# A change to a kernel

A Trainium2 kernel in Tile. Each change is traced through the code before it is run; then its result is given, and at the end why.

## The inputs

From the reference program:

~~~python
D_MODEL = 1024
BATCH = 1
SEQ = 512
DEPTH = 1
CHUNK = 64
Q_BLOCK = 128
HEAD_DIM = 64
D_MIX = D_MODEL
SB_HEADS = 8
SB_WIDTH = SB_HEADS * HEAD_DIM
RW_WIDTH = D_MIX - SB_WIDTH
RW_HEADS = RW_WIDTH // HEAD_DIM
DECAY_LORA = 64
AAA_LORA = 64
GATE_LORA = 128
RW_PROJ = 3 * RW_WIDTH + DECAY_LORA + AAA_LORA + GATE_LORA
PROJ_WIDTH = 3 * SB_WIDTH + RW_PROJ
D_FF = 2816
FFN_HALF = 0.5
RMS_EPS = 1e-6
LNX_EPS = 64e-5
kernel_name = "hybrid_stickbreak_rwkv7_macaron"
_drawn_inputs = setup_inputs
def setup_inputs(seed: int = 0) -> dict:
    key = jax.random.key(seed)
    ks = jax.random.split(key, 26)
    L, D = DEPTH, D_MODEL
    f32 = jnp.float32
    def nrm(k, shape, scale):
        return scale * jax.random.normal(k, shape, f32)
    def gain(k, shape):
        return 1.0 + 0.05 * jax.random.normal(k, shape, f32)
    return {
        "x": jax.random.normal(ks[0], (BATCH, SEQ, D), f32),
        "norm_ffn1": gain(ks[1], (L, D)),
        "ffn1_gate": nrm(ks[2], (L, D, D_FF), D ** -0.5),
        "ffn1_up": nrm(ks[3], (L, D, D_FF), D ** -0.5),
        "ffn1_down": nrm(ks[4], (L, D_FF, D), D_FF ** -0.5),
        "norm_mix": gain(ks[5], (L, D)),
        "w_in": nrm(ks[6], (L, D, PROJ_WIDTH), D ** -0.5),
        "sb_q_norm": gain(ks[7], (L, HEAD_DIM)),
        "sb_k_norm": gain(ks[8], (L, HEAD_DIM)),
        "sb_out_norm": gain(ks[9], (L, SB_WIDTH)),
        "rw_mu": jax.random.uniform(ks[10], (L, RW_PROJ), f32),
        "rw_w0": jax.random.uniform(ks[11], (L, RW_WIDTH), f32, minval=-5.0, maxval=-1.0),
        "rw_w2": nrm(ks[12], (L, DECAY_LORA, RW_WIDTH), 0.5 * DECAY_LORA ** -0.5),
        "rw_a0": nrm(ks[13], (L, RW_WIDTH), 0.1),
        "rw_a2": nrm(ks[14], (L, AAA_LORA, RW_WIDTH), 0.5 * AAA_LORA ** -0.5),
        "rw_g2": nrm(ks[15], (L, GATE_LORA, RW_WIDTH), GATE_LORA ** -0.5),
        "rw_k_k": 0.85 + 0.05 * jax.random.normal(ks[16], (L, RW_WIDTH), f32),
        "rw_k_a": gain(ks[17], (L, RW_WIDTH)),
        "rw_r_k": nrm(ks[18], (L, RW_HEADS, HEAD_DIM), 0.1),
        "rw_ln_w": gain(ks[19], (L, RW_WIDTH)),
        "rw_ln_b": nrm(ks[20], (L, RW_WIDTH), 0.01),
        "w_out": nrm(ks[21], (L, D_MIX, D), D_MIX ** -0.5),
        "norm_ffn2": gain(ks[22], (L, D)),
        "ffn2_gate": nrm(ks[23], (L, D, D_FF), D ** -0.5),
        "ffn2_up": nrm(ks[24], (L, D, D_FF), D ** -0.5),
        "ffn2_down": nrm(ks[25], (L, D_FF, D), D_FF ** -0.5),
    }
def setup_inputs(seed=0):
    import zlib
    import numpy as np
    out = dict(_drawn_inputs(seed))
    spreads = {}
    factors = {'sb_q_norm': 4.327,
     'sb_k_norm': 4.67,
     'rw_w2': 6.372,
     'rw_a0': 4.463,
     'rw_k_k': 5.029,
     'rw_k_a': 3.541,
     'rw_ln_w': 4.053,
     'rw_ln_b': 23.277,
     'norm_ffn2': 3.555}
    for name, (base, spread) in spreads.items():
        noise = np.random.default_rng([zlib.crc32(name.encode()), seed]).standard_normal(out[name].shape)
        drawn = base * np.exp(spread * noise) if base else spread * noise
        out[name] = __import__('jax').numpy.asarray(drawn.astype(out[name].dtype))
    for name, factor in factors.items():
        out[name] = (out[name] * factor).astype(out[name].dtype)
    return out
~~~

## The kernel

This version passes the check below.

~~~python
from contextlib import ExitStack
import numpy as np
import concourse.bass as bass
import concourse.tile as tile
from concourse import mybir
F32 = mybir.dt.float32
F32R = mybir.dt.float32r
BF16 = mybir.dt.bfloat16
U32 = mybir.dt.uint32
AF = mybir.ActivationFunctionType
ALU = mybir.AluOpType
MUL, ADD, SUB, MAX, MIN = ALU.mult, ALU.add, ALU.subtract, ALU.max, ALU.min
P = 128
T = 512
D = 1024
DFF = 2816
KD = D // P
NF = DFF // P
CH = 64
NCH = T // CH
SB = 16
NLEV = 2
NBK = 8 * NCH
RMS_EPS = 1e-6
LNX_EPS = 64e-5
KAPPA = float(np.exp(-0.5))
VEC = {}
_off = 0
for _n, _w in (("nf1", 8), ("nmx", 8), ("nf2", 8), ("mu", 14), ("w0", 4), ("a0", 4), ("kk", 4),
               ("ka", 4), ("rk", 4), ("lnw", 4), ("lnb", 4), ("son", 4), ("qn", 1), ("kn", 1)):
    VEC[_n] = _off
    _off += _w
NVEC = _off
CST = {}
_off = 0
for _n, _w in (("ident", 128), ("blk", 128), ("cen", 64), ("i64", 64), ("mA", 128), ("mk", 128), ("d16", 64),
               ("seg", 64)):
    CST[_n] = (_off, _off + _w)
    _off += _w
NCST = _off
def _constants():
    r = np.arange(P)
    r6 = r % CH
    c = np.arange(CH)
    cst = np.zeros((P, NCST), np.float32)
    def put(n, a):
        cst[:, CST[n][0]:CST[n][1]] = a
    put("ident", np.eye(P))
    put("blk", (r[:, None] // CH) == (r[None, :] // CH))
    put("i64", r6[:, None] == c[None, :])
    put("cen", (r6[:, None] == c[None, :]) - 1.0 / CH)
    put("mA", np.concatenate([r6[:, None] < c[None, :], r6[:, None] <= c[None, :]], 1))
    put("mk", r[None, :] >= r[:, None])
    put("d16", (r6[:, None] // SB) == (c[None, :] // SB))
    put("seg", np.broadcast_to(c[None, :] != 0, (P, CH)))
    lev = []
    s = SB
    while s < CH:
        lev.append((r6[:, None] // (2 * s) == c[None, :] // (2 * s))
                   & (r6[:, None] % (2 * s) >= s) & (c[None, :] % (2 * s) < s))
        s *= 2
    return cst, np.concatenate(lev, 1).astype(np.uint32)
def layer(ctx, tc, a, out, dbg=None):
    nc = tc.nc
    pc = ctx.enter_context(tc.tile_pool(name="pc", bufs=1))
    pw = ctx.enter_context(tc.tile_pool(name="pw", bufs=1))
    pb = ctx.enter_context(tc.tile_pool(name="pb", bufs=1))
    pd = ctx.enter_context(tc.tile_pool(name="pd", bufs=1, space=bass.MemoryType.DRAM))
    pp = ctx.enter_context(tc.tile_pool(name="pp", bufs=1, space=bass.MemoryType.PSUM))
    uid = [0]
    def nm(s):
        uid[0] += 1
        return f"{s}_{uid[0]}"
    NB = {"x": 16, "q": 5, "r": 29, "g": 8, "o": 4, "a": 12, "f": 4}
    NM = {"acc": 2, "y": 1, "po": 1, "mr": 2, "ma": 2}
    NW = 3
    def slot(tag, s="t", dt=F32, shape=None):
        return pb.tile(shape or [P, T], dt, tag="s" + tag, name=nm(s), bufs=NB[tag])
    def quad(s, dt=F32):
        return pb.tile([P, 2 * T], dt, tag="sq", name=nm(s), bufs=NB["q"])
    def bank(tag, s, shape=None):
        return pp.tile(shape or [P, T], F32, tag=tag, name=nm(s), bufs=NM[tag])
    def small(shape, s="sm", bufs=4):
        return pc.tile(shape, F32, tag=s, name=nm(s), bufs=bufs)
    def c3(ap, f=CH):
        return ap.rearrange("p (c f) -> p c f", f=f)
    X = [pc.tile([P, T], F32, name=f"x{k}") for k in range(KD)]
    vec = pc.tile([P, NVEC], F32, name="vec")
    cst = pc.tile([P, NCST], F32, name="cst")
    lev = pc.tile([P, NLEV * CH], U32, name="lev")
    ones = pc.tile([P, 1], F32, name="ones")
    nc.vector.memset(ones, 1.0 / D)
    nhalf = pc.tile([P, 4], F32, name="nhalf")
    nc.vector.memset(nhalf, -0.5)
    epsr = pc.tile([P, 1], F32, name="epsr")
    nc.vector.memset(epsr, RMS_EPS)
    epsl = pc.tile([P, 1], F32, name="epsl")
    nc.vector.memset(epsl, LNX_EPS)
    sig_insts = []
    pre = [None]
    def act(out_, in_, func, **kw):
        ins = nc.scalar.activation(out_, in_, func, **kw)
        if func in (AF.Exp, AF.Ln):
            follow(ins, pre[0])
        elif func in (AF.Sigmoid, AF.Tanh):
            sig_insts.append(ins)
        return ins
    def follow(ins, before):
        tc.add_manual_dep(ins.ins, before.ins.name,
                          mybir.DependencyInfo(mybir.DependencyClass.NoSync, mybir.DependencyReason.DATA), reason="act")
    def v(n, j=0):
        return vec[:, VEC[n] + j:VEC[n] + j + 1]
    def cs(n):
        return cst[:, CST[n][0]:CST[n][1]]
    def load_split(src, n, s="w"):
        raw = pw.tile([P, T], F32, tag="raw", name=nm(s), bufs=NW)
        nc.sync.dma_start(raw[:, :n], src)
        hi = pw.tile([P, T], F32R, tag="whi", name=nm(s + "h"), bufs=NW)
        lo = pw.tile([P, T], F32R, tag="wlo", name=nm(s + "l"), bufs=NW)
        nc.scalar.copy(hi[:, :n], raw[:, :n])
        nc.gpsimd.tensor_tensor(lo[:, :n], raw[:, :n], hi[:, :n].bitcast(F32), SUB)
        return hi, lo
    def mm3(ps, lh, ll, rh, rl, start, stop):
        nc.tensor.matmul(ps, lhsT=lh, rhs=rh, start=start, stop=False)
        nc.tensor.matmul(ps, lhsT=lh, rhs=rl, start=False, stop=False)
        nc.tensor.matmul(ps, lhsT=ll, rhs=rh, start=False, stop=stop)
    def split(src, tag, scale=None, s="o"):
        if tag == "q":
            t_ = quad(s, F32R)
            hi, lo = t_[:, 0:T], t_[:, T:2 * T]
        else:
            hi = slot(tag, s + "h", F32R)
            lo = slot(tag, s + "l", F32R)
        if scale is None:
            nc.scalar.copy(hi, src)
            nc.vector.tensor_tensor(lo, src, hi.bitcast(F32), SUB)
        else:
            act(hi, src, AF.Copy, scale=scale)
            nc.vector.scalar_tensor_tensor(lo, src, scale, hi.bitcast(F32), MUL, SUB)
        return hi, lo
    def norm_in(g):
        return [split(X[k], "x", v(g, k), "x") for k in range(KD)]
    def norm_scale(want_e=False):
        tot = None
        for k in range(KD):
            sq = slot("r", "sq")
            act(sq, X[k], AF.Square)
            if tot is None:
                tot = sq
            else:
                (nc.gpsimd if k < KD - 1 else nc.vector).tensor_tensor(tot, tot, sq, ADD)
        ps = bank("mr", "ms")
        for j in range(4):
            nc.tensor.matmul(ps[:, j:j + 1], lhsT=tot[:, j * P:(j + 1) * P], rhs=ones, start=True, stop=True)
        ms = small([P, 4], "ms")
        nc.vector.tensor_scalar(ms, ps[:, 0:4], RMS_EPS, None, ADD)
        rs = small([P, 4], "rs")
        nc.gpsimd.tensor_tensor(rs, ms, nhalf, ALU.pow)
        def spread(src, scale):
            pb_ = bank("mr", "sp")
            for j in range(4):
                nc.tensor.matmul(pb_[:, j * P:(j + 1) * P], lhsT=src[:, j:j + 1].to_broadcast([P, P]),
                                 rhs=cs("ident"), start=True, stop=True)
            S_ = slot("f", "S")
            nc.vector.tensor_scalar(S_, pb_, scale, None, MUL)
            return S_
        S = spread(rs, 1.0)
        E = spread(ms, RMS_EPS) if want_e else None
        return S, rs, E
    def gemm(ps, wsrc, xs):
        n = len(xs)
        for k0 in range(0, n, 4):
            kn = min(4, n - k0)
            wh, wl = load_split(wsrc[:, k0 * P:(k0 + kn) * P], kn * P)
            for k in range(k0, k0 + kn):
                ks = slice((k - k0) * P, (k - k0 + 1) * P)
                mm3(ps, wh[:, ks], wl[:, ks], xs[k][0], xs[k][1], k == 0, k == n - 1)
    def dense(wsrc, xs, s):
        ps = bank("acc", s)
        gemm(ps, wsrc, xs)
        return ps
    def ffn(g, wgu, wd, last):
        xs = norm_in(g)
        S = None
        hid = []
        home = ["q"] * NB["q"] + ["r"] * ((NB["r"] - 2) // 2) + ["o"] * (NB["o"] // 2) + ["g"] * (NB["g"] // 2)
        for f in range(NF):
            pg = dense(wgu[2 * f], xs, "g")
            if S is None:
                S, _, _ = norm_scale()
            pu = dense(wgu[2 * f + 1], xs, "u")
            t = slot("a", "t")
            nc.vector.tensor_tensor(t, pg, S, MUL)
            sg = slot("a", "sg")
            act(sg, t, AF.Silu)
            u = slot("a", "u")
            nc.vector.tensor_tensor(u, pu, S, MUL)
            h = slot("a", "h")
            nc.gpsimd.tensor_tensor(h, sg, u, MUL)
            hid.append(split(h, home[f] if f < len(home) else "a", None, "hd"))
        for m in range(KD):
            ps = dense(wd[m], hid, "dn")
            if last:
                o = slot("a", "out")
                nc.vector.scalar_tensor_tensor(o, ps, 0.5, X[m], MUL, ADD)
                nc.sync.dma_start(out[m], o)
            else:
                nc.vector.scalar_tensor_tensor(X[m], ps, 0.5, X[m], MUL, ADD)
    nc.sync.dma_start(vec, a["vec"])
    for k in range(KD):
        nc.sync.dma_start(X[k], a["xT"][k])
    nc.sync.dma_start(cst, a["cst"])
    nc.sync.dma_start(lev, a["lev"])
    ffn("nf1", a["wgu1"], a["wd1"], False)
    if dbg == "ffn1":
        for k in range(KD):
            nc.sync.dma_start(out[k], X[k])
        return
    w2a2 = slot("g", "w2a2")
    nc.sync.dma_start(w2a2, a["w2a2"])
    g2 = slot("f", "g2")
    nc.sync.dma_start(g2, a["g2"])
    seg = slot("r", "seg")
    nc.gpsimd.tensor_scalar(c3(seg), cs("seg").unsqueeze(1).to_broadcast([P, NCH, CH]), 1.0, None, MUL)
    derived = pc.tile([P, 20], F32, name="derived")
    omu = derived[:, 0:14]
    nc.vector.tensor_scalar(omu, vec[:, VEC["mu"]:VEC["mu"] + 14], -1.0, 1.0, MUL, ADD)
    oka = derived[:, 14:18]
    nc.vector.tensor_scalar(oka, vec[:, VEC["ka"]:VEC["ka"] + 4], -1.0, 1.0, MUL, ADD)
    gq8 = derived[:, 18:19]
    nc.vector.tensor_scalar(gq8, v("qn"), CH ** -0.5, None, MUL)
    ninf = pc.tile([P, P], BF16, name="ninf")
    nc.vector.tensor_scalar(ninf, cs("ident"), -1e30, None, MUL)
    mkb = pc.tile([P, P], BF16, name="mkb")
    nc.vector.tensor_copy(mkb, cs("mk"))
    def eye():
        z = slot("r", "Z")
        nc.gpsimd.tensor_scalar(c3(z), cs("i64").unsqueeze(1).to_broadcast([P, NCH, CH]), 1.0, None, MUL)
        return z
    xs = norm_in("nmx")
    pwa = dense(a["wrw"][12], xs, "wa")
    S, rs, E = norm_scale(True)
    def shifted(ps, mi, tag, s):
        u = slot(tag, s + "u")
        nc.vector.tensor_tensor(u, ps, S, MUL)
        x_ = slot(tag, s)
        act(x_, u, AF.Copy, scale=omu[:, mi:mi + 1])
        nc.vector.scalar_tensor_tensor(x_[:, 1:T], u[:, 0:T - 1], v("mu", mi), x_[:, 1:T], MUL, ADD)
        return x_
    xwa = shifted(pwa, 12, "r", "xwa")
    xg = shifted(dense(a["wrw"][13], xs, "xg"), 13, "r", "xg")
    act(xwa[0:CH], xwa[0:CH], AF.Tanh)
    sgx = slot("f", "sgx")
    act(sgx, xg, AF.Sigmoid)
    Gs, av = [], []
    for j in range(4):
        js = slice(j * P, (j + 1) * P)
        pw_ = bank("mr", "lw")
        nc.tensor.matmul(pw_, lhsT=w2a2[0:CH, js], rhs=xwa[0:CH], start=True, stop=True)
        sw = slot("r", "sw")
        act(sw, pw_, AF.Sigmoid, bias=v("w0", j))
        pa_ = bank("mr", "la")
        nc.tensor.matmul(pa_, lhsT=w2a2[CH:P, js], rhs=xwa[CH:P], start=True, stop=True)
        aj = slot("g", "a")
        act(aj, pa_, AF.Sigmoid, bias=v("a0", j))
        gj = slot("g", "Gs")
        nc.vector.tensor_tensor_scan(gj, seg, sw, 0.0, MUL, ADD)
        Gs.append(gj)
        av.append(aj)
    pre[0] = nc.scalar.preload_act_table_set("natural_log_exp_and_others")
    for ins in sig_insts:
        follow(pre[0], ins)
    rows = (slice(0, CH), slice(CH, P))
    ctxs = {}
    outs = {}
    def rw_dense(j):
        xk = shifted(dense(a["wrw"][4 + j], xs, "k"), 4 + j, "r", "xk")
        sq = slot("r", "ksq")
        act(sq, xk, AF.Square, scale=v("kk", j))
        pn = bank("mr", "kn")
        nc.tensor.matmul(pn, lhsT=cs("blk"), rhs=sq, start=True, stop=True)
        nc.vector.tensor_scalar(sq, pn, 1e-24, None, MAX)
        act(sq, sq, AF.Ln)
        act(sq, sq, AF.Exp, scale=-0.5)
        kn = slot("r", "kkn")
        nc.vector.scalar_tensor_tensor(kn, xk, v("kk", j), sq, MUL, MUL)
        kf = slot("r", "kf")
        nc.vector.tensor_scalar(kf, av[j], v("ka", j), oka[:, j:j + 1], MUL, ADD)
        nc.vector.tensor_tensor(kf, kf, xk, MUL)
        yield
        xr = shifted(dense(a["wrw"][j], xs, "r"), j, "r", "xr")
        Pd = slot("r", "Pd")
        act(Pd, Gs[j], AF.Exp, scale=-KAPPA)
        PC = small([P, NCH], "PC", 4)
        nc.gpsimd.tensor_scalar(PC.unsqueeze(2), c3(Pd)[:, :, CH - 1:CH], 1.0, None, MUL)
        AR = quad("AR")
        ar = c3(AR, P)
        nc.vector.scalar_tensor_tensor(ar[:, :, 1:CH], c3(kn)[:, :, 1:CH], -1.0, c3(Pd)[:, :, 0:CH - 1], MUL, MUL)
        nc.vector.tensor_scalar(ar[:, :, 0:1], c3(kn)[:, :, 0:1], -1.0, None, MUL)
        nc.vector.tensor_tensor(ar[:, :, CH:P], c3(xr), c3(Pd), MUL)
        nc.vector.scalar_tensor_tensor(xr, xr, v("rk", j), kf, MUL, MUL)
        pbn = bank("mr", "bn")
        nc.tensor.matmul(pbn, lhsT=cs("blk"), rhs=xr, start=True, stop=True)
        bv = slot("r", "bv")
        nc.scalar.copy(bv, pbn)
        Pi = slot("r", "Pi")
        act(Pi, Gs[j], AF.Exp, scale=KAPPA)
        BK = quad("BK")
        bk = c3(BK, P)
        nc.vector.tensor_tensor(kn, kn, av[j], MUL)
        for src, q in ((kn, 0), (kf, 1)):
            for p, eng in ((0, nc.vector), (1, nc.gpsimd)):
                o_ = slice(CH * (q ^ p), CH * (q ^ p) + CH)
                eng.tensor_tensor(bk[rows[p], :, o_], c3(src[rows[p]]), c3(Pi[rows[p]]), MUL)
        yield
        xv = shifted(dense(a["wrw"][8 + j], xs, "v"), 8 + j, "r", "xv")
        nc.vector.tensor_tensor(bv, bv, xv, MUL)
        UV = [slot("r", "UV") for _ in range(2)]
        pt = bank("mr", "tV")
        for c in range(NCH):
            cc = slice(c * CH, (c + 1) * CH)
            for p in range(2):
                nc.tensor.matmul(pt[rows[1 - p], cc], lhsT=xv[rows[p], cc], rhs=cs("cen")[rows[p]],
                                 start=True, stop=True)
        for p in range(2):
            nc.scalar.copy(UV[p][rows[1 - p]], pt[rows[1 - p]])
        ctxs[j] = dict(PC=PC, AR=AR, BK=BK, bv=bv, UV=UV)
        yield
    def rw_inverse(j):
        AR, BK, UV = (ctxs[j][n] for n in ("AR", "BK", "UV"))
        ar, bk = c3(AR, P), c3(BK, P)
        Aa = [slot("r", "Aa") for _ in range(2)]
        Ar = [slot("r", "Ar") for _ in range(2)]
        for h in range(2):
            hs = slice(4 * h, 4 * h + 4)
            for p in range(2):
                pa = bank("mr", "A")
                for c in range(4 * h, 4 * h + 4):
                    cp = slice((c % 4) * P, (c % 4 + 1) * P)
                    nc.tensor.matmul(pa[:, cp], lhsT=bk[rows[p], c], rhs=ar[rows[p], c], start=True, stop=True)
                for dst, o_ in ((Aa, slice(0, CH)), (Ar, slice(CH, P))):
                    nc.vector.tensor_tensor(c3(dst[p])[:, hs], c3(pa, P)[:, :, o_],
                                            cs("mA")[:, o_].unsqueeze(1).to_broadcast([P, 4, CH]), MUL)
            yield 2.5
        da = pd.tile([2, CH, NCH, CH], F32, name=nm("da"))
        G = slot("r", "G")
        Lb = G[0:NBK, 0:256]
        for p in range(2):
            nc.sync.dma_start(da[p], c3(Aa[p])[rows[p]])
        for p in range(2):
            for b in range(4):
                sl = slice(SB * b, SB * b + SB)
                r0 = (4 * p + b) * NCH
                nc.sync.dma_start(G[r0:r0 + NCH, 0:256].rearrange("c (s t) -> c s t", t=SB),
                                  da[p, sl, :, sl].rearrange("s c t -> c s t"))
        BKT = []
        for p in range(2):
            pt = bank("mr", "tB")
            for c in range(NCH):
                nc.tensor.transpose(pt[:, c * CH:(c + 1) * CH], bk[rows[p], c], cs("i64")[rows[p]])
            d = slot("r", "BKT")
            nc.scalar.copy(d, pt)
            BKT.append(d)
        pw0 = bank("mr", "W0")
        for c in range(NCH):
            cc = slice(c * CH, (c + 1) * CH)
            for p in range(2):
                o = rows[1 - p]
                nc.tensor.matmul(pw0[rows[p], cc], lhsT=Aa[p][o, cc], rhs=UV[p][o, cc], start=True, stop=True)
        W0 = slot("r", "W0")
        nc.scalar.copy(W0, pw0)
        yield 8
        H = slot("r", "H")
        Xb = c3(H[0:NBK, 0:256], SB)
        nc.gpsimd.memset(H[0:NBK, 0:256], 0.0)
        nc.gpsimd.memset(H[0:NBK, 0:256:SB + 1], 1.0)
        for i in range(1, SB):
            tmp = G[0:NBK, 256:256 + i * i].rearrange("c (k s) -> c k s", s=i)
            nc.vector.tensor_tensor(tmp, Lb[:, i:i + SB * i:SB].unsqueeze(1).to_broadcast([NBK, i, i]),
                                    Xb[:, 0:i, 0:i].rearrange("c s k -> c k s"), MUL)
            nc.vector.tensor_reduce(Xb[:, i:i + 1, 0:i].rearrange("c s k -> c (s k)"), tmp, mybir.AxisListType.X, ADD)
        nc.vector.tensor_copy(c3(H[0:NBK, 256:512], SB), Xb.rearrange("c i k -> c k i"))
        db = pd.tile([NBK, 2, SB, SB], F32, name=nm("db"))
        nc.sync.dma_start(db.rearrange("n f i k -> n (f i k)"), H[0:NBK])
        for q in range(8):
            for f in range(2):
                nc.sync.dma_start(G[SB * q:SB * q + SB, f * P:(f + 1) * P].rearrange("i (c k) -> i c k", k=SB),
                                  db[NCH * q:NCH * q + NCH, f].rearrange("c i k -> i c k"))
        yield 12
        d16 = cs("d16").rearrange("p (b k) -> p b k", k=SB).unsqueeze(1).to_broadcast([P, NCH, 4, SB])
        X2 = []
        for f in range(2):
            x_ = slot("r", "X")
            nc.gpsimd.tensor_tensor(x_.rearrange("p (c b k) -> p c b k", b=4, k=SB),
                                    c3(G[:, f * P:(f + 1) * P], SB).unsqueeze(2).to_broadcast([P, NCH, 4, SB]),
                                    d16, MUL)
            X2.append(x_)
        Xm, XT = X2
        def prod(l, r):
            ps = bank("mr", "inv")
            for c in range(NCH):
                cc = slice(c * CH, (c + 1) * CH)
                for p in range(2):
                    l_ = l[p] if isinstance(l, list) else l
                    nc.tensor.matmul(ps[rows[p], cc], lhsT=l_[rows[p], cc], rhs=r[rows[p], cc], start=True, stop=True)
            return ps
        for i in range(NLEV):
            ps = prod(Aa, Xm)
            Z = eye()
            nc.vector.copy_predicated(c3(Z), lev[:, i * CH:(i + 1) * CH].unsqueeze(1).to_broadcast([P, NCH, CH]),
                                      c3(ps))
            if i < NLEV - 1:
                psx = prod(XT, Z)
                Xm = slot("r", "X")
                nc.scalar.copy(Xm, psx)
            pst = prod(Z, XT)
            XT = slot("r", "XT")
            nc.scalar.copy(XT, pst)
            yield 6
        ctxs[j].update(Ar=Ar, BKT=BKT, W0=W0, XT=XT)
    def rw_chain(j):
        js = slice(j * P, (j + 1) * P)
        PC, AR, bv, UV, Ar, BKT, W0, XT = (ctxs[j][n] for n in ("PC", "AR", "bv", "UV", "Ar", "BKT", "W0", "XT"))
        py = bank("y", "y")
        Sm = None
        for c in range(NCH):
            cc = slice(c * CH, (c + 1) * CH)
            a_ = slice(c * P, c * P + CH)
            r_ = slice(c * P + CH, (c + 1) * P)
            W = W0[:, cc]
            if c:
                pw_ = bank("mr", "W", [P, CH])
                for p in range(2):
                    nc.tensor.matmul(pw_[rows[p]], lhsT=AR[rows[p], a_], rhs=Sm[rows[p]], start=True, stop=True)
                W = small([P, CH], "W", 3)
                nc.vector.tensor_tensor(W, pw_, W0[:, cc], ADD)
            pu = bank("mr", "U", [P, CH])
            for p in range(2):
                nc.tensor.matmul(pu[rows[p]], lhsT=XT[rows[p], cc], rhs=W[rows[p]], start=True, stop=True)
            for p in range(2):
                nc.vector.tensor_copy(UV[p][rows[p], cc], pu[rows[p]])
            Sn = None
            if c < NCH - 1:
                pS = bank("mr", "S", [P, CH])
                for p in range(2):
                    nc.tensor.matmul(pS[rows[p]], lhsT=BKT[p][:, cc], rhs=UV[p][:, cc], start=True, stop=True)
                Sn = small([P, CH], "S", 3)
                pcs = PC[:, c:c + 1]
                if c:
                    SP = small([P, CH], "SP", 3)
                    nc.vector.tensor_scalar(SP, Sm, pcs, None, MUL)
                    nc.vector.scalar_tensor_tensor(Sn, pS, pcs, SP, MUL, ADD)
                else:
                    nc.vector.tensor_scalar(Sn, pS, pcs, None, MUL)
                for p in range(2):
                    nc.tensor.matmul(py[rows[p], cc], lhsT=Sm[rows[p]], rhs=AR[rows[p], r_], start=True,
                                     stop=False) if c else None
            elif c:
                for p in range(2):
                    nc.tensor.matmul(py[rows[p], cc], lhsT=Sm[rows[p]], rhs=AR[rows[p], r_], start=True, stop=False)
            for p in range(2):
                nc.tensor.matmul(py[rows[p], cc], lhsT=UV[p][:, cc], rhs=Ar[p][:, cc], start=c == 0, stop=True)
            Sm = Sn
            yield 4
        yr = slot("r", "yr")
        act(yr, py, AF.Square)
        pv = bank("mr", "var")
        nc.tensor.matmul(pv, lhsT=cs("blk"), rhs=yr, start=True, stop=True)
        act(yr, pv, AF.Ln, scale=1.0 / CH, bias=epsl)
        act(yr, yr, AF.Exp, scale=-0.5)
        nc.vector.scalar_tensor_tensor(yr, py, v("lnw", j), yr, MUL, MUL)
        nc.vector.scalar_tensor_tensor(yr, yr, v("lnb", j), bv, ADD, ADD)
        pg = bank("mr", "g")
        nc.tensor.matmul(pg, lhsT=g2[:, js], rhs=sgx, start=True, stop=True)
        o = slot("g", "orw")
        nc.vector.tensor_tensor(o, pg, yr, MUL)
        outs[4 + j] = o
        yield 5
    Vt = []
    def values():
        for half in range(2):
            ps2 = [bank("acc", "sv") for _ in range(2)]
            for k in range(KD):
                wh, wl = load_split(a["wv"][k], T, "wv")
                for i in range(2):
                    ts_ = slice((2 * half + i) * P, (2 * half + i + 1) * P)
                    mm3(ps2[i], xs[k][0][:, ts_], xs[k][1][:, ts_], wh, wl, k == 0, k == KD - 1)
            for i in range(2):
                tt = 2 * half + i
                Vt.append(slot("a", "Vt"))
                act(Vt[tt], ps2[i], AF.Copy, scale=rs[:, tt:tt + 1])
            yield
    def qknorm(ps, gain, s):
        rn = slot("a", s + "rn")
        act(rn, ps, AF.Square, scale=CH ** -0.5)
        pm = bank("ma", s + "m")
        nc.tensor.matmul(pm, lhsT=cs("blk"), rhs=rn, start=True, stop=True)
        nc.vector.tensor_tensor(rn, pm, E, ADD)
        act(rn, rn, AF.Ln)
        act(rn, rn, AF.Exp, scale=-0.5)
        nc.vector.scalar_tensor_tensor(rn, ps, gain, rn, MUL, MUL)
        return rn
    def att_dense(j):
        qh = qknorm(dense(a["wqk"][j], xs, "q"), gq8, "q")
        yield
        kh = qknorm(dense(a["wqk"][4 + j], xs, "k"), v("kn"), "k")
        ctxs["q", j] = qh, kh
        yield
    def att_core(j):
        qh, kh = ctxs["q", j]
        po = bank("po", "o")
        for i in range(4):
            L = (i + 1) * P
            for p in range(2):
                pz = bank("ma", "z")
                nc.tensor.matmul(pz[:, 0:L], lhsT=qh[rows[p], i * P:L], rhs=kh[rows[p], 0:L], start=True, stop=False)
                nc.tensor.matmul(pz[:, i * P:L], lhsT=ninf, rhs=mkb, start=False, stop=True)
                l = slot("a", "l")
                act(l[:, 0:L], pz[:, 0:L], AF.Abs)
                act(l[:, 0:L], l[:, 0:L], AF.Exp, scale=-1.0)
                act(l[:, 0:L], l[:, 0:L], AF.Ln, bias=1.0)
                r = slot("a", "r")
                nc.vector.tensor_scalar(r[:, 0:L], pz[:, 0:L], 0.0, None, MAX)
                nc.vector.tensor_tensor_scan(l[:, 0:L][:, ::-1], r[:, 0:L][:, ::-1], l[:, 0:L][:, ::-1], 0.0, ADD, ADD)
                nc.vector.tensor_tensor(r[:, 0:L], pz[:, 0:L], l[:, 0:L], SUB)
                pt = bank("ma", "wT")
                for b in range(i + 1):
                    nc.tensor.transpose(pt[:, b * P:(b + 1) * P], r[:, b * P:(b + 1) * P], cs("ident"))
                at = slot("a", "at")
                act(at[:, 0:L], pt[:, 0:L], AF.Exp)
                hd = 2 * j + p
                for b in range(i + 1):
                    nc.tensor.matmul(po[rows[p], i * P:L], lhsT=Vt[b][:, hd * CH:(hd + 1) * CH],
                                     rhs=at[:, b * P:(b + 1) * P], start=b == 0, stop=b == i)
                yield 3 + 0.5 * i
        rn = slot("a", "orn")
        act(rn, po, AF.Square, scale=CH ** -0.5)
        pm = bank("ma", "om")
        nc.tensor.matmul(pm, lhsT=cs("blk"), rhs=rn, start=True, stop=True)
        act(rn, pm, AF.Ln, bias=epsr)
        act(rn, rn, AF.Exp, scale=-0.5)
        o = slot("g", "osb")
        nc.vector.scalar_tensor_tensor(o, po, v("son", j), rn, MUL, MUL)
        outs[j] = o
        yield 4
    def project(j):
        if dbg == "mix":
            for k in (j, 4 + j):
                nc.sync.dma_start(out[k], outs[k])
            return
        o2 = [split(outs[4 + j], "o", None, "or"), split(outs[j], "o", None, "os")]
        for q in range(4):
            wh, wl = load_split(a["wo"][4 * j + q], T, "wo")
            for mm in range(2):
                m = 2 * q + mm
                ps = bank("acc", "wo")
                for e in range(2):
                    ks = slice((2 * mm + e) * P, (2 * mm + e + 1) * P)
                    mm3(ps, wh[:, ks], wl[:, ks], o2[e][0], o2[e][1], e == 0, e == 1)
                nc.vector.tensor_tensor(X[m], ps, X[m], ADD)
                yield 1.5
    STRETCH = 1.5
    todo = [
        ("A0", rw_dense(0), [], 5.2), ("A1", rw_dense(1), ["A0"], 5.2),
        ("V", values(), ["A1"], 10.4), ("Q0", att_dense(0), ["V"], 5.2), ("A2", rw_dense(2), ["Q0", "I1"], 5.2),
        ("Q1", att_dense(1), ["A2"], 5.2), ("A3", rw_dense(3), ["Q1", "I2"], 5.2), ("Q2", att_dense(2), ["A3"], 5.2),
        ("Q3", att_dense(3), ["Q2"], 5.2),
        ("I0", rw_inverse(0), ["A0"], None), ("I1", rw_inverse(1), ["A1", "I0"], None),
        ("I2", rw_inverse(2), ["A2", "I1"], None), ("I3", rw_inverse(3), ["A3", "I2"], None),
        ("C0", rw_chain(0), ["I0"], None), ("C1", rw_chain(1), ["I1", "C0"], None),
        ("C2", rw_chain(2), ["I2", "C1"], None), ("C3", rw_chain(3), ["I3", "C2"], None),
        ("T0", att_core(0), ["Q0"], None), ("T1", att_core(1), ["Q1", "T0"], None),
        ("T2", att_core(2), ["Q2", "T1"], None), ("T3", att_core(3), ["Q3", "T2"], None),
        ("P0", project(0), ["T0", "C0"], None), ("P1", project(1), ["T1", "C1", "P0"], None),
        ("P2", project(2), ["T2", "C2", "P1"], None), ("P3", project(3), ["T3", "C3", "P2"], None),
    ]
    ended = {}
    clock = {}
    while todo:
        best = None
        for i, (n, g, need, d) in enumerate(todo):
            if all(x in ended for x in need):
                t_ = clock.setdefault(n, max([ended[x] for x in need], default=0.0))
                if best is None or t_ < best[0]:
                    best = (t_, i)
        n, g, need, d = todo[best[1]]
        w = next(g, "end")
        if w == "end":
            ended[n] = clock[n]
            todo.pop(best[1])
        else:
            clock[n] += (d or w) * STRETCH if d else w
    if dbg == "mix":
        return
    ffn("nf2", a["wgu2"], a["wd2"], True)
def _tiles(w, pad=None):
    k, n = w.shape
    return np.ascontiguousarray(w.reshape(k // P, P, n // P, P).transpose(2, 1, 0, 3).reshape(n // P, P, k))
def host_arrays(inp):
    i = {k: np.asarray(x)[0] for k, x in inp.items()}
    def cols(x):
        return np.asarray(x).reshape(-1, P).T
    def gu(g, u):
        t = np.stack([_tiles(g), _tiles(u)], 1)
        return np.ascontiguousarray(t.reshape(2 * NF, P, D))
    d = {}
    d["xT"] = np.ascontiguousarray(i["x"].T).reshape(KD, P, T)
    d["vec"] = np.ascontiguousarray(np.concatenate(
        [cols(i[n]) for n in ("norm_ffn1", "norm_mix", "norm_ffn2", "rw_mu", "rw_w0", "rw_a0", "rw_k_k", "rw_k_a",
                              "rw_r_k", "rw_ln_w", "rw_ln_b", "sb_out_norm")]
        + [cols(np.concatenate([i[n], i[n]])) for n in ("sb_q_norm", "sb_k_norm")], 1))
    d["cst"], d["lev"] = _constants()
    d["wgu1"] = gu(i["ffn1_gate"], i["ffn1_up"])
    d["wgu2"] = gu(i["ffn2_gate"], i["ffn2_up"])
    d["wd1"] = _tiles(i["ffn1_down"])
    d["wd2"] = _tiles(i["ffn2_down"])
    w = i["w_in"]
    d["wqk"] = _tiles(w[:, 0:1024])
    d["wv"] = np.ascontiguousarray(w[:, 1024:1536]).reshape(KD, P, T)
    d["wrw"] = _tiles(w[:, 1536:])
    w = i["w_out"].reshape(2, 4, P, 4, 2, P)[::-1]
    d["wo"] = np.ascontiguousarray(w.transpose(1, 3, 2, 4, 0, 5)).reshape(16, P, T)
    d["w2a2"] = np.ascontiguousarray(np.concatenate([i["rw_w2"], i["rw_a2"]], 0))
    d["g2"] = np.ascontiguousarray(i["rw_g2"])
    return d
def build(d, dbg=None):
    import concourse.bacc as bacc
    nc = bacc.Bacc("TRN2", target_bir_lowering=False, num_devices=1)
    a = {n: nc.dram_tensor(n, x.shape, mybir.dt.from_np(x.dtype), kind="ExternalInput").ap() for n, x in d.items()}
    out = nc.dram_tensor("out", (KD, P, T), F32, kind="ExternalOutput").ap()
    with tile.TileContext(nc) as tc, ExitStack() as ctx:
        layer(ctx, tc, a, out, dbg)
    return nc
def kernel(**inputs):
    from concourse.bass_utils import run_bass_kernel_spmd
    d = host_arrays(inputs)
    nc = build(d)
    r = run_bass_kernel_spmd(nc, [d], core_ids=[0])
    o = np.asarray(r.results[0]["out"]).reshape(D, T)
    return np.ascontiguousarray(o.T).reshape(1, T, D)
~~~

## The check

Each version is built for the chip and then run in the instruction-level simulator with its race detector on. The run must end, and the outputs must be finite and agree with the reference within bounds. A version can fail by a data race, a semaphore race, a deadlock, NaN or inf, wrong values, a read of memory that it has not written, or a refusal by the build. The simulator fills memory that was never written with NaN and refuses most reads of bytes that still belong to an earlier tile. Tile gives a tile its slot at its first write; tiles of one tag take their slots in the order in which the code first writes them, while other ready work may be reordered; a deadlock over slots is found when the kernel is built.

## Change 1, to the kernel above

~~~diff
--- before.py
+++ after.py
@@ -71,8 +71,8 @@
     def nm(s):
         uid[0] += 1
         return f"{s}_{uid[0]}"
-    NB = {"x": 16, "q": 5, "r": 29, "g": 8, "o": 4, "a": 12, "f": 4}
-    NM = {"acc": 2, "y": 1, "po": 1, "mr": 2, "ma": 2}
+    NB = {"x": 16, "q": 5, "r": 13, "i": 14, "c": 1, "v": 4, "k": 4, "g": 8, "o": 4, "a": 5, "f": 4}
+    NM = {"acc": 3, "y": 1, "mc": 1, "ma": 3}
     NW = 3
     def slot(tag, s="t", dt=F32, shape=None):
         return pb.tile(shape or [P, T], dt, tag="s" + tag, name=nm(s), bufs=NB[tag])
@@ -149,7 +149,7 @@
                 tot = sq
             else:
                 (nc.gpsimd if k < KD - 1 else nc.vector).tensor_tensor(tot, tot, sq, ADD)
-        ps = bank("mr", "ms")
+        ps = bank("mc", "ms")
         for j in range(4):
             nc.tensor.matmul(ps[:, j:j + 1], lhsT=tot[:, j * P:(j + 1) * P], rhs=ones, start=True, stop=True)
         ms = small([P, 4], "ms")
@@ -157,7 +157,7 @@
         rs = small([P, 4], "rs")
         nc.gpsimd.tensor_tensor(rs, ms, nhalf, ALU.pow)
         def spread(src, scale):
-            pb_ = bank("mr", "sp")
+            pb_ = bank("mc", "sp")
             for j in range(4):
                 nc.tensor.matmul(pb_[:, j * P:(j + 1) * P], lhsT=src[:, j:j + 1].to_broadcast([P, P]),
                                  rhs=cs("ident"), start=True, stop=True)
@@ -183,7 +183,7 @@
         xs = norm_in(g)
         S = None
         hid = []
-        home = ["q"] * NB["q"] + ["r"] * ((NB["r"] - 2) // 2) + ["o"] * (NB["o"] // 2) + ["g"] * (NB["g"] // 2)
+        home = [t_ for t_, n_ in (("q", 5), ("i", 8), ("r", 6), ("k", 2), ("v", 2)) for _ in range(n_)]
         for f in range(NF):
             pg = dense(wgu[2 * f], xs, "g")
             if S is None:
@@ -234,7 +234,7 @@
     mkb = pc.tile([P, P], BF16, name="mkb")
     nc.vector.tensor_copy(mkb, cs("mk"))
     def eye():
-        z = slot("r", "Z")
+        z = slot("i", "Z")
         nc.gpsimd.tensor_scalar(c3(z), cs("i64").unsqueeze(1).to_broadcast([P, NCH, CH]), 1.0, None, MUL)
         return z
     xs = norm_in("nmx")
@@ -255,11 +255,11 @@
     Gs, av = [], []
     for j in range(4):
         js = slice(j * P, (j + 1) * P)
-        pw_ = bank("mr", "lw")
+        pw_ = bank("mc", "lw")
         nc.tensor.matmul(pw_, lhsT=w2a2[0:CH, js], rhs=xwa[0:CH], start=True, stop=True)
         sw = slot("r", "sw")
         act(sw, pw_, AF.Sigmoid, bias=v("w0", j))
-        pa_ = bank("mr", "la")
+        pa_ = bank("mc", "la")
         nc.tensor.matmul(pa_, lhsT=w2a2[CH:P, js], rhs=xwa[CH:P], start=True, stop=True)
         aj = slot("g", "a")
         act(aj, pa_, AF.Sigmoid, bias=v("a0", j))
@@ -273,11 +273,13 @@
     rows = (slice(0, CH), slice(CH, P))
     ctxs = {}
     outs = {}
-    def rw_dense(j):
-        xk = shifted(dense(a["wrw"][4 + j], xs, "k"), 4 + j, "r", "xk")
+    def item_k(j):
+        ps = dense(a["wrw"][4 + j], xs, "k")
+        yield
+        xk = shifted(ps, 4 + j, "r", "xk")
         sq = slot("r", "ksq")
         act(sq, xk, AF.Square, scale=v("kk", j))
-        pn = bank("mr", "kn")
+        pn = bank("acc", "kn")
         nc.tensor.matmul(pn, lhsT=cs("blk"), rhs=sq, start=True, stop=True)
         nc.vector.tensor_scalar(sq, pn, 1e-24, None, MAX)
         act(sq, sq, AF.Ln)
@@ -287,8 +289,12 @@
         kf = slot("r", "kf")
         nc.vector.tensor_scalar(kf, av[j], v("ka", j), oka[:, j:j + 1], MUL, ADD)
         nc.vector.tensor_tensor(kf, kf, xk, MUL)
-        yield
-        xr = shifted(dense(a["wrw"][j], xs, "r"), j, "r", "xr")
+        ctxs[j] = dict(kn=kn, kf=kf)
+    def item_r(j):
+        ps = dense(a["wrw"][j], xs, "r")
+        yield
+        kn, kf = ctxs[j]["kn"], ctxs[j]["kf"]
+        xr = shifted(ps, j, "r", "xr")
         Pd = slot("r", "Pd")
         act(Pd, Gs[j], AF.Exp, scale=-KAPPA)
         PC = small([P, NCH], "PC", 4)
@@ -299,7 +305,7 @@
         nc.vector.tensor_scalar(ar[:, :, 0:1], c3(kn)[:, :, 0:1], -1.0, None, MUL)
         nc.vector.tensor_tensor(ar[:, :, CH:P], c3(xr), c3(Pd), MUL)
         nc.vector.scalar_tensor_tensor(xr, xr, v("rk", j), kf, MUL, MUL)
-        pbn = bank("mr", "bn")
+        pbn = bank("acc", "bn")
         nc.tensor.matmul(pbn, lhsT=cs("blk"), rhs=xr, start=True, stop=True)
         bv = slot("r", "bv")
         nc.scalar.copy(bv, pbn)
@@ -312,11 +318,15 @@
             for p, eng in ((0, nc.vector), (1, nc.gpsimd)):
                 o_ = slice(CH * (q ^ p), CH * (q ^ p) + CH)
                 eng.tensor_tensor(bk[rows[p], :, o_], c3(src[rows[p]]), c3(Pi[rows[p]]), MUL)
-        yield
-        xv = shifted(dense(a["wrw"][8 + j], xs, "v"), 8 + j, "r", "xv")
+        ctxs[j].update(PC=PC, AR=AR, BK=BK, bv=bv)
+    def item_v(j):
+        ps = dense(a["wrw"][8 + j], xs, "v")
+        yield
+        bv = ctxs[j]["bv"]
+        xv = shifted(ps, 8 + j, "r", "xv")
         nc.vector.tensor_tensor(bv, bv, xv, MUL)
         UV = [slot("r", "UV") for _ in range(2)]
-        pt = bank("mr", "tV")
+        pt = bank("acc", "tV")
         for c in range(NCH):
             cc = slice(c * CH, (c + 1) * CH)
             for p in range(2):
@@ -324,26 +334,25 @@
                                  start=True, stop=True)
         for p in range(2):
             nc.scalar.copy(UV[p][rows[1 - p]], pt[rows[1 - p]])
-        ctxs[j] = dict(PC=PC, AR=AR, BK=BK, bv=bv, UV=UV)
-        yield
-    def rw_inverse(j):
+        ctxs[j]["UV"] = UV
+    def item_a(j):
+        yield
         AR, BK, UV = (ctxs[j][n] for n in ("AR", "BK", "UV"))
         ar, bk = c3(AR, P), c3(BK, P)
-        Aa = [slot("r", "Aa") for _ in range(2)]
-        Ar = [slot("r", "Ar") for _ in range(2)]
+        Aa = [slot("i", "Aa") for _ in range(2)]
+        Ar = [slot("i", "Ar") for _ in range(2)]
         for h in range(2):
             hs = slice(4 * h, 4 * h + 4)
             for p in range(2):
-                pa = bank("mr", "A")
+                pa = bank("acc", "A")
                 for c in range(4 * h, 4 * h + 4):
                     cp = slice((c % 4) * P, (c % 4 + 1) * P)
                     nc.tensor.matmul(pa[:, cp], lhsT=bk[rows[p], c], rhs=ar[rows[p], c], start=True, stop=True)
                 for dst, o_ in ((Aa, slice(0, CH)), (Ar, slice(CH, P))):
                     nc.vector.tensor_tensor(c3(dst[p])[:, hs], c3(pa, P)[:, :, o_],
                                             cs("mA")[:, o_].unsqueeze(1).to_broadcast([P, 4, CH]), MUL)
-            yield 2.5
         da = pd.tile([2, CH, NCH, CH], F32, name=nm("da"))
-        G = slot("r", "G")
+        G = slot("i", "G")
         Lb = G[0:NBK, 0:256]
         for p in range(2):
             nc.sync.dma_start(da[p], c3(Aa[p])[rows[p]])
@@ -355,22 +364,21 @@
                                   da[p, sl, :, sl].rearrange("s c t -> c s t"))
         BKT = []
         for p in range(2):
-            pt = bank("mr", "tB")
+            pt = bank("acc", "tB")
             for c in range(NCH):
                 nc.tensor.transpose(pt[:, c * CH:(c + 1) * CH], bk[rows[p], c], cs("i64")[rows[p]])
-            d = slot("r", "BKT")
+            d = slot("i", "BKT")
             nc.scalar.copy(d, pt)
             BKT.append(d)
-        pw0 = bank("mr", "W0")
+        pw0 = bank("acc", "W0")
         for c in range(NCH):
             cc = slice(c * CH, (c + 1) * CH)
             for p in range(2):
                 o = rows[1 - p]
                 nc.tensor.matmul(pw0[rows[p], cc], lhsT=Aa[p][o, cc], rhs=UV[p][o, cc], start=True, stop=True)
-        W0 = slot("r", "W0")
+        W0 = slot("i", "W0")
         nc.scalar.copy(W0, pw0)
-        yield 8
-        H = slot("r", "H")
+        H = slot("i", "H")
         Xb = c3(H[0:NBK, 0:256], SB)
         nc.gpsimd.memset(H[0:NBK, 0:256], 0.0)
         nc.gpsimd.memset(H[0:NBK, 0:256:SB + 1], 1.0)
@@ -386,18 +394,21 @@
             for f in range(2):
                 nc.sync.dma_start(G[SB * q:SB * q + SB, f * P:(f + 1) * P].rearrange("i (c k) -> i c k", k=SB),
                                   db[NCH * q:NCH * q + NCH, f].rearrange("c i k -> i c k"))
-        yield 12
+        ctxs[j].update(Aa=Aa, Ar=Ar, BKT=BKT, W0=W0, G=G)
+    def item_i(j):
+        yield
+        Aa, G = ctxs[j]["Aa"], ctxs[j]["G"]
         d16 = cs("d16").rearrange("p (b k) -> p b k", k=SB).unsqueeze(1).to_broadcast([P, NCH, 4, SB])
         X2 = []
         for f in range(2):
-            x_ = slot("r", "X")
+            x_ = slot("i", "X")
             nc.gpsimd.tensor_tensor(x_.rearrange("p (c b k) -> p c b k", b=4, k=SB),
                                     c3(G[:, f * P:(f + 1) * P], SB).unsqueeze(2).to_broadcast([P, NCH, 4, SB]),
                                     d16, MUL)
             X2.append(x_)
         Xm, XT = X2
         def prod(l, r):
-            ps = bank("mr", "inv")
+            ps = bank("acc", "inv")
             for c in range(NCH):
                 cc = slice(c * CH, (c + 1) * CH)
                 for p in range(2):
@@ -411,13 +422,12 @@
                                       c3(ps))
             if i < NLEV - 1:
                 psx = prod(XT, Z)
-                Xm = slot("r", "X")
+                Xm = slot("i", "X")
                 nc.scalar.copy(Xm, psx)
             pst = prod(Z, XT)
-            XT = slot("r", "XT")
+            XT = slot("i", "XT")
             nc.scalar.copy(XT, pst)
-            yield 6
-        ctxs[j].update(Ar=Ar, BKT=BKT, W0=W0, XT=XT)
+        ctxs[j]["XT"] = XT
     def rw_chain(j):
         js = slice(j * P, (j + 1) * P)
         PC, AR, bv, UV, Ar, BKT, W0, XT = (ctxs[j][n] for n in ("PC", "AR", "bv", "UV", "Ar", "BKT", "W0", "XT"))
@@ -429,19 +439,19 @@
             r_ = slice(c * P + CH, (c + 1) * P)
             W = W0[:, cc]
             if c:
-                pw_ = bank("mr", "W", [P, CH])
+                pw_ = bank("mc", "W", [P, CH])
                 for p in range(2):
                     nc.tensor.matmul(pw_[rows[p]], lhsT=AR[rows[p], a_], rhs=Sm[rows[p]], start=True, stop=True)
                 W = small([P, CH], "W", 3)
                 nc.vector.tensor_tensor(W, pw_, W0[:, cc], ADD)
-            pu = bank("mr", "U", [P, CH])
+            pu = bank("mc", "U", [P, CH])
             for p in range(2):
                 nc.tensor.matmul(pu[rows[p]], lhsT=XT[rows[p], cc], rhs=W[rows[p]], start=True, stop=True)
             for p in range(2):
                 nc.vector.tensor_copy(UV[p][rows[p], cc], pu[rows[p]])
             Sn = None
             if c < NCH - 1:
-                pS = bank("mr", "S", [P, CH])
+                pS = bank("mc", "S", [P, CH])
                 for p in range(2):
                     nc.tensor.matmul(pS[rows[p]], lhsT=BKT[p][:, cc], rhs=UV[p][:, cc], start=True, stop=True)
                 Sn = small([P, CH], "S", 3)
@@ -461,54 +471,49 @@
             for p in range(2):
                 nc.tensor.matmul(py[rows[p], cc], lhsT=UV[p][:, cc], rhs=Ar[p][:, cc], start=c == 0, stop=True)
             Sm = Sn
-            yield 4
-        yr = slot("r", "yr")
+            yield 3
+        yr = slot("c", "yr")
         act(yr, py, AF.Square)
-        pv = bank("mr", "var")
+        pv = bank("mc", "var")
         nc.tensor.matmul(pv, lhsT=cs("blk"), rhs=yr, start=True, stop=True)
         act(yr, pv, AF.Ln, scale=1.0 / CH, bias=epsl)
         act(yr, yr, AF.Exp, scale=-0.5)
         nc.vector.scalar_tensor_tensor(yr, py, v("lnw", j), yr, MUL, MUL)
         nc.vector.scalar_tensor_tensor(yr, yr, v("lnb", j), bv, ADD, ADD)
-        pg = bank("mr", "g")
+        pg = bank("mc", "g")
         nc.tensor.matmul(pg, lhsT=g2[:, js], rhs=sgx, start=True, stop=True)
         o = slot("g", "orw")
         nc.vector.tensor_tensor(o, pg, yr, MUL)
         outs[4 + j] = o
         yield 5
     Vt = []
-    def values():
-        for half in range(2):
-            ps2 = [bank("acc", "sv") for _ in range(2)]
-            for k in range(KD):
-                wh, wl = load_split(a["wv"][k], T, "wv")
-                for i in range(2):
-                    ts_ = slice((2 * half + i) * P, (2 * half + i + 1) * P)
-                    mm3(ps2[i], xs[k][0][:, ts_], xs[k][1][:, ts_], wh, wl, k == 0, k == KD - 1)
+    def item_sv(half):
+        ps2 = [bank("acc", "sv") for _ in range(2)]
+        for k in range(KD):
+            wh, wl = load_split(a["wv"][k], T, "wv")
             for i in range(2):
-                tt = 2 * half + i
-                Vt.append(slot("a", "Vt"))
-                act(Vt[tt], ps2[i], AF.Copy, scale=rs[:, tt:tt + 1])
-            yield
-    def qknorm(ps, gain, s):
-        rn = slot("a", s + "rn")
+                ts_ = slice((2 * half + i) * P, (2 * half + i + 1) * P)
+                mm3(ps2[i], xs[k][0][:, ts_], xs[k][1][:, ts_], wh, wl, k == 0, k == KD - 1)
+        yield
+        for i in range(2):
+            tt = 2 * half + i
+            Vt.append(slot("v", "Vt"))
+            act(Vt[tt], ps2[i], AF.Copy, scale=rs[:, tt:tt + 1])
+    def item_qk(j, e):
+        ps = dense(a["wqk"][4 * e + j], xs, "qk"[e])
+        yield
+        rn = slot("k", "rn")
         act(rn, ps, AF.Square, scale=CH ** -0.5)
-        pm = bank("ma", s + "m")
+        pm = bank("acc", "qm")
         nc.tensor.matmul(pm, lhsT=cs("blk"), rhs=rn, start=True, stop=True)
         nc.vector.tensor_tensor(rn, pm, E, ADD)
         act(rn, rn, AF.Ln)
         act(rn, rn, AF.Exp, scale=-0.5)
-        nc.vector.scalar_tensor_tensor(rn, ps, gain, rn, MUL, MUL)
-        return rn
-    def att_dense(j):
-        qh = qknorm(dense(a["wqk"][j], xs, "q"), gq8, "q")
-        yield
-        kh = qknorm(dense(a["wqk"][4 + j], xs, "k"), v("kn"), "k")
-        ctxs["q", j] = qh, kh
-        yield
+        nc.vector.scalar_tensor_tensor(rn, ps, v("kn") if e else gq8, rn, MUL, MUL)
+        ctxs["qk", j, e] = rn
     def att_core(j):
-        qh, kh = ctxs["q", j]
-        po = bank("po", "o")
+        qh, kh = ctxs["qk", j, 0], ctxs["qk", j, 1]
+        po = bank("ma", "o")
         for i in range(4):
             L = (i + 1) * P
             for p in range(2):
@@ -543,7 +548,8 @@
         nc.vector.scalar_tensor_tensor(o, po, v("son", j), rn, MUL, MUL)
         outs[j] = o
         yield 4
-    def project(j):
+    def item_p(j):
+        yield
         if dbg == "mix":
             for k in (j, 4 + j):
                 nc.sync.dma_start(out[k], outs[k])
@@ -558,38 +564,61 @@
                     ks = slice((2 * mm + e) * P, (2 * mm + e + 1) * P)
                     mm3(ps, wh[:, ks], wl[:, ks], o2[e][0], o2[e][1], e == 0, e == 1)
                 nc.vector.tensor_tensor(X[m], ps, X[m], ADD)
-                yield 1.5
     STRETCH = 1.5
-    todo = [
-        ("A0", rw_dense(0), [], 5.2), ("A1", rw_dense(1), ["A0"], 5.2),
-        ("V", values(), ["A1"], 10.4), ("Q0", att_dense(0), ["V"], 5.2), ("A2", rw_dense(2), ["Q0", "I1"], 5.2),
-        ("Q1", att_dense(1), ["A2"], 5.2), ("A3", rw_dense(3), ["Q1", "I2"], 5.2), ("Q2", att_dense(2), ["A3"], 5.2),
-        ("Q3", att_dense(3), ["Q2"], 5.2),
-        ("I0", rw_inverse(0), ["A0"], None), ("I1", rw_inverse(1), ["A1", "I0"], None),
-        ("I2", rw_inverse(2), ["A2", "I1"], None), ("I3", rw_inverse(3), ["A3", "I2"], None),
-        ("C0", rw_chain(0), ["I0"], None), ("C1", rw_chain(1), ["I1", "C0"], None),
-        ("C2", rw_chain(2), ["I2", "C1"], None), ("C3", rw_chain(3), ["I3", "C2"], None),
-        ("T0", att_core(0), ["Q0"], None), ("T1", att_core(1), ["Q1", "T0"], None),
-        ("T2", att_core(2), ["Q2", "T1"], None), ("T3", att_core(3), ["Q3", "T2"], None),
-        ("P0", project(0), ["T0", "C0"], None), ("P1", project(1), ["T1", "C1", "P0"], None),
-        ("P2", project(2), ["T2", "C2", "P1"], None), ("P3", project(3), ["T3", "C3", "P2"], None),
-    ]
-    ended = {}
-    clock = {}
-    while todo:
-        best = None
-        for i, (n, g, need, d) in enumerate(todo):
-            if all(x in ended for x in need):
-                t_ = clock.setdefault(n, max([ended[x] for x in need], default=0.0))
-                if best is None or t_ < best[0]:
-                    best = (t_, i)
-        n, g, need, d = todo[best[1]]
-        w = next(g, "end")
-        if w == "end":
-            ended[n] = clock[n]
-            todo.pop(best[1])
+    K, R, V, A, I, Q, PR = item_k, item_r, item_v, item_a, item_i, item_qk, item_p
+    stream = [
+        (K, (0,)), (R, (0,)), (V, (0,)), (item_sv, (0,)), (A, (0,)), (item_sv, (1,)), (Q, (0, 0)), (Q, (0, 1)), (I, (0,)),
+        (K, (1,)), (R, (1,)), (V, (1,)), (Q, (1, 0)), (A, (1,)), (Q, (1, 1)), (K, (2,)), (R, (2,)), (I, (1,)),
+        (V, (2,)), (PR, (0,)), (A, (2,)), (Q, (2, 0)), (Q, (2, 1)), (K, (3,)), (I, (2,)), (R, (3,)),
+        (V, (3,)), (PR, (1,)), (A, (3,)), (Q, (3, 0)), (Q, (3, 1)), (I, (3,)), (PR, (2,)), (PR, (3,))]
+    cost = {K: 6.5, R: 6.5, V: 6, A: 5, I: 4, Q: 6.5, PR: 11, item_sv: 10.5}
+    done = {}
+    now = {"D": 0.0, "C": 0.0, "T": 0.0}
+    pend = None
+    pos = 0
+    side = {"C": [(("C", j), rw_chain(j), (I, j)) for j in range(4)],
+            "T": [(("T", j), att_core(j), (Q, j, 1)) for j in range(4)]}
+    def dense_step():
+        nonlocal pend, pos
+        if pos == len(stream):
+            it = None
         else:
-            clock[n] += (d or w) * STRETCH if d else w
+            f, args = stream[pos]
+            it = (f(*args), (f, *args))
+            pos += 1
+            next(it[0])
+            now["D"] += cost[f] * STRETCH
+        if pend:
+            for _ in pend[0]:
+                pass
+            done[pend[1]] = now["D"]
+        pend = it
+    def ready(q):
+        return bool(side[q]) and side[q][0][2] in done
+    while pos < len(stream) or pend or side["C"] or side["T"]:
+        for q in "CT":
+            if ready(q) and side[q][0][0] not in now:
+                now[side[q][0][0]] = 1
+                now[q] = max(now[q], done[side[q][0][2]])
+        opts = [(now[q], q) for q in "CT" if ready(q)]
+        dn = pos < len(stream) or pend
+        if dn:
+            need = []
+            if pos < len(stream) and stream[pos][0] is PR:
+                j = stream[pos][1][0]
+                need = [q for q in "CT" if (q, j) not in done]
+            if not need:
+                opts.append((now["D"], "D"))
+        q = min(opts)[1]
+        if q == "D":
+            dense_step()
+        else:
+            w = next(side[q][0][1], "end")
+            if w == "end":
+                done[side[q][0][0]] = now[q]
+                side[q].pop(0)
+            else:
+                now[q] += w
     if dbg == "mix":
         return
     ffn("nf2", a["wgu2"], a["wd2"], True)
~~~

### Trace

1. The hunks, in order.
   - NB: r 29 to 13, a 12 to 5, new tags i 14, c 1, v 4, k 4. NM: acc 3, y 1, mc 1, ma 3; mr and po are gone.
   - `norm_scale` and `spread`: mr to mc.
   - `ffn`: `home` is rebuilt from pairs (q 5, i 8, r 6, k 2, v 2).
   - `eye`: r to i. The lora products use mc.
   - `rw_dense` is cut into `item_k`, `item_r`, `item_v`, with state in `ctxs[j]` and helper banks in acc.
   - `rw_inverse` is cut into `item_a` and `item_i`, with tiles in tag i and banks in acc.
   - `rw_chain`: banks in mc, `yr` in c, yield 3.
   - `values` becomes `item_sv`, `att_dense` becomes `item_qk` (tags v and k). `po` moves to ma. `project` becomes `item_p`.
   - The scheduler becomes one dense stream with a one-item lag, plus side queues C and T.

2. Space. In units of 2 KiB per partition, old: 16 + 2·5 + 29 + 8 + 4 + 12 + 4 = 83. New: 16 + 10 + 13 + 14 + 1 + 4 + 4 + 8 + 4 + 5 + 4 = 83. The totals are equal, so SBUF does not grow. PSUM, old: 2+1+1+2+2 = 8 banks. New: 3+1+1+3 = 8, exactly the 8 banks that the Trainium skill's PSUM page gives. Space closes.

3. Names. Does any `bank("mr"` or `bank("po"` remain? `norm_scale`, the lora loop, the items, the inverse, the chain and attention all use mc, acc, y or ma in the after version. `NB["i"]`, `NB["c"]`, `NB["v"]` and `NB["k"]` exist. No key is missing.

4. `ffn` slots. The line is `home = [t_ for t_, n_ in (("q", 5), ("i", 8), ("r", 6), ("k", 2), ("v", 2)) for _ in range(n_)]`, 23 entries for NF = 22. Each f runs `hid.append(split(h, home[f], ...))`. Outside q, `split` writes two tiles: `hi = slot(tag, ...)` and `lo = slot(tag, ...)`.
   - f = 0..4: q, one quad each, 5 of 5 slots.
   - f = 5..12: i, eight entries, 16 tiles.
   - f = 13..18: r, 12 tiles of 13.
   - f = 19, 20: k, 4 of 4.
   - f = 21: v, 2 of 4.

   Tag i has `bufs=NB["i"]` = 14. Entries f = 5..11 take 14 tiles, so f = 12 asks for tiles 15 and 16.

5. Can tile 15 get a slot before it is needed? A slot of i returns only after the last reader of the tile in it. The readers of `hid` are in `for m in range(KD): ps = dense(wd[m], hid, "dn")`, and each m reads all 22 pairs. The last read of hid[5] is in m = 7. The group for m = 0 runs k = 0..21 in the code's order and includes hid[12], whose `hi` is tile 15 of i. The Trainium skill's TensorE page says that matmuls start and complete in program order, so the m = 7 reads follow the m = 0 read of hid[12].

   The cycle is: the write of hid[12] hi needs a slot of i; that slot needs the m = 7 products; those follow m = 0; and m = 0 needs hid[12]. Even without queue order, the banks close it: acc has three banks, and m = 7 can only take one after earlier groups have finished, each of which needs hid[12].

6. Could i hold fewer live tiles? Every `hid` pair is kept in the list and read in every m, and no i tile is used in `ffn` otherwise. In the first `ffn`, `eye`, `item_a` and `item_i` have not been traced yet, so they supply no early release either. Fourteen slots against sixteen simultaneously live tiles holds for both `ffn` calls. The before version's list took q 5, r 13 pairs (26 of 29), o 2 pairs of 4 tiles, then g 2 of its 4 pairs to reach 22 entries, so each tag stayed within its bufs. With seven for i the new list would sum to exactly 22 and also fit; the printed eight does not.

7. Remaining tags in `ffn`. Tag r first holds the `sq` tiles of `norm_scale`: eight are written, all released once summed or multiplied by `ones`, before 12 hidden tiles take slots. Tag a has 5 slots and each f uses t, sg, u, h, all released in the chain. mc with one bank: ms is read by `tensor_scalar`, then `spread` reuses it. None of these locks.

8. acc in the mix. `item_sv(0)` holds 2 banks while V(0)'s `ps` is pending, 3 in all. V's tail then reads `ps` in `shifted` before `pt` asks for a bank, so that bank frees first. `item_sv(1)` with A(0) pending: 2 held, one bank rotates through the `pa`, `tB` and `W0` tiles. `item_sv(1)` pending with Q(0,0): 3 held, and the tail of sv needs no new bank. These places are live.

9. Handed-over state. `item_r` reads `ctxs[j]["kn"]` after its yield. `dense_step` starts the new item up to its yield, then drains the pending one, so K's tail has stored `kn` and `kf` before R's tail runs. `item_a` reads AR, BK and UV after its yield, when V's tail has run. `item_i` reads G and Aa likewise, several items after A. `PR` waits until `("C", j)` and `("T", j)` are in `done`. Names resolve in order at trace time.

10. Ranking. The overcommitted tag i in the first `ffn` is certain on every schedule and comes before any mix code. It surfaces when Tile schedules at build, as a cycle over slots, with no bytes read wrongly first. The tight tags of the mix come later and do not change the outcome. The forecast is a deadlock at hid[12] of the first `ffn`.

Verdict before the run: it deadlocks (chance of passing: 2 in 100).

### Result

The version deadlocked.

~~~text
DeadlockException: Deadlock detected!
Tile hdh_283_1279 (needed by I-1281, InstTensorCopy from kernel.py::135) is waiting for a slot of tag 'si' of pool 'pb' (bufs=14); all of that tag's slots are held by hdh_143_677, hdh_163_763, hdh_183_849, hdh_203_935, hdh_223_1021, hdh_243_1107, hdh_263_1193, hdl_144_678, hdl_164_764, hdl_184_850, hdl_204_936, hdl_224_1022, hdl_244_1108, hdl_264_1194.
Tile wh_486_2164 (needed by I-2166, InstTensorCopy from kernel.py::120) is waiting for a slot of tag 'whi' of pool 'pw' (bufs=3); all of that tag's slots are held by wh_476_2114, wh_479_2132, wh_482_2150.
Tile w_494_2216 (needed by I-2217, InstDMACopy from kernel.py::117) is waiting for a slot of tag 'raw' of pool 'pw' (bufs=3); all of that tag's slots are held by w_485_2162, w_488_2180, w_491_2198.
If the tiles on a line above must be live at the same time, raise bufs= for their tag or give some of them another tag.
  line 666, in kernel: nc = build(d)
  line 660, in build: with tile.TileContext(nc) as tc, ExitStack() as ctx:
~~~

## Trying a fix

Steps 4 and 5 found it: hdh_283_1279 is the hi tile of f = 12, and the seven hdh and seven hdl holders fill bufs=14 of 'si'. The waits on 'whi' and 'raw' are blocked weight loads behind it. Only ("i", 8) is at fault; seven keeps 22 homes.

~~~diff
--- before.py
+++ after.py
@@ -184,5 +184,5 @@
         S = None
         hid = []
-        home = [t_ for t_, n_ in (("q", 5), ("i", 8), ("r", 6), ("k", 2), ("v", 2)) for _ in range(n_)]
+        home = [t_ for t_, n_ in (("q", 5), ("i", 7), ("r", 6), ("k", 2), ("v", 2)) for _ in range(n_)]
         for f in range(NF):
             pg = dense(wgu[2 * f], xs, "g")
~~~

Both calls of ffn now hold 5 quads and 14, 12, 4 and 4 tiles in i, r, k and v, each within its bufs, and space is unchanged. A fault hidden in the mix is the risk: A(1) would need 15 tiles of i if chain 0 still held six, but its clock ends at 131.75, before the A(1) tail at 138.75. Chain 1 reads its last i tiles at 204, before 207, so a pass is likely. Chance of passing: 92 in 100.

The patched version passed the check.

The run confirms that seven entries for `i` close the deadlock in both `ffn` calls, and that the tight tags of the mix hide no second fault for this check; the patched version was not run on a chip. The patch cures the fault by lowering the demand to 14 tiles. It adds no ordering and gives up nothing of the split into items. No other printed place needs the same mending.

## Why change 1 failed

Tiles of one tag that are live together must fit its `bufs`. The message to raise `bufs` or give some of them another tag states the rule, and the loop over `m`, which reads all of `hid` in every trip, makes it bind. Before the change `home` was computed from `NB` itself, by terms such as `(NB["r"] - 2) // 2`, so its tile counts followed the slots; the new list has literal counts.

On a chip. The build stops while the instructions are being ordered, so no program exists and nothing reaches a chip.

The trace in hindsight. Step 4 found the count and step 5 decided it by closing the cycle through the m = 7 readers. One argument in step 5 does not hold as given: the in-order rule of the TensorE page concerns matmuls already issued, while other ready work may be reordered when the build schedules it, so the rule does not by itself put the m = 7 reads after m = 0. The step's second argument, over the three `acc` banks, carries the cycle, and the forecast stands. Step 6's remark that seven entries would fit is borne out by the patched version. What steps 7 to 9 say of the tight tags and of the state passed between items agrees with its pass, since it keeps those lines. The trace did not count the tiles of tag i in the mix; the forecast of the try supplied that count.

To carry over. When a change re-homes long-lived tiles across tags, count tiles per entry (here two, hi and lo) times entries against each tag's bufs, and look for a loop that keeps all of them live to its last trip. The list's length alone decides nothing: the earlier list had 24 entries for 22 trips and passed, since the entries that it used fitted their tags.
